# Mixture-of-experts stage: token gathers per four experts, hidden-feature order of the expert weights, and the schedule of the down-weight loads

A Trainium2 kernel in raw Bass, reviewed for correctness before it was run.

## The reference

~~~python
import jax, jax.numpy as jnp
from jax import lax
import numpy as np
D_MODEL = 1024
BATCH = 1
SEQ = 256
DEPTH = 1
DEC_BATCH = 8
DEC_SEQ = 1
PAST_LEN = 1024
PAGE_SIZE = 128
R_HEADS = 4
R_DK = 128
R_DV = 256
R_CHUNK = 128
A_HEADS = 8
A_DH = 128
MOBA_BLOCK = 256
MOBA_TOPK = 3
Q_CHUNK = 64
ROPE_THETA = 10000.0
N_GROUPS = 4
EXPERTS_PER_GROUP = 8
N_EXPERTS = N_GROUPS * EXPERTS_PER_GROUP
D_EXPERT = 256
TOP_K_INNER = 2
EPS = 1e-6
R_QK_W = R_HEADS * R_DK
R_V_W = R_HEADS * R_DV
A_W = A_HEADS * A_DH
D_IN = 2 * R_QK_W + 2 * R_V_W + 3 * A_W + 2 * D_MODEL
kernel_name = 'retention_moba_hier_moe_step'
def rmsnorm(x, g):
    xf = x.astype(jnp.float32)
    y = xf * lax.rsqrt(jnp.mean(xf * xf, axis=-1, keepdims=True) + EPS)
    return (y * g.astype(jnp.float32)).astype(x.dtype)
def rope(x, pos):
    half = x.shape[-1] // 2
    inv = ROPE_THETA ** (-jnp.arange(half, dtype=jnp.float32) / half)
    ang = pos.astype(jnp.float32)[:, None] * inv[None, :]
    cos = jnp.cos(ang)[None, :, None, :]
    sin = jnp.sin(ang)[None, :, None, :]
    xf = x.astype(jnp.float32)
    x1, x2 = xf[..., :half], xf[..., half:]
    return jnp.concatenate([x1 * cos - x2 * sin, x2 * cos + x1 * sin], axis=-1).astype(x.dtype)
def project(h, w_in):
    z = jnp.einsum('bld,de->ble', h, w_in)
    sizes = (R_QK_W, R_QK_W, R_V_W, R_V_W, A_W, A_W, A_W, D_MODEL, D_MODEL)
    points = [sum(sizes[:i]) for i in range(1, len(sizes))]
    return jnp.split(z, points, axis=-1)
def retention_log_decay():
    return jnp.log(1.0 - 2.0 ** (-5.0 - jnp.arange(R_HEADS, dtype=jnp.float32)))
def retention_chunk(s, qkv):
    q, k, v = qkv
    L = q.shape[1]
    ld = retention_log_decay()
    i = jnp.arange(L, dtype=jnp.float32)
    diff = i[:, None] - i[None, :]
    dmask = jnp.where(diff >= 0, jnp.exp(ld[:, None, None] * jnp.maximum(diff, 0.0)), 0.0)
    qf, kf, vf = q.astype(jnp.float32), k.astype(jnp.float32), v.astype(jnp.float32)
    scores = jnp.einsum('bihd,bjhd->bhij', qf, kf) * dmask[None]
    inner = jnp.einsum('bhij,bjhe->bihe', scores, vf)
    cross = jnp.einsum('bihd,bhde->bihe', qf, s) * jnp.exp(ld[None, None, :, None] * (i + 1.0)[None, :, None, None])
    k_dec = kf * jnp.exp(ld[None, None, :, None] * (L - 1.0 - i)[None, :, None, None])
    s_new = s * jnp.exp(ld * L)[None, :, None, None] + jnp.einsum('bjhd,bjhe->bhde', k_dec, vf)
    return s_new, inner + cross
def retention(q, k, v, s0, chunk):
    B, L = q.shape[:2]
    nc = L // chunk
    def chunks(t):
        return t.reshape(B, nc, chunk, *t.shape[2:]).swapaxes(0, 1)
    s_fin, o = lax.scan(retention_chunk, s0, (chunks(q), chunks(k), chunks(v)))
    return s_fin, o.swapaxes(0, 1).reshape(B, L, R_HEADS, R_DV)
def retention_output(o, g):
    B, L = o.shape[:2]
    mu = jnp.mean(o, axis=-1, keepdims=True)
    var = jnp.mean(jnp.square(o - mu), axis=-1, keepdims=True)
    y = ((o - mu) * lax.rsqrt(var + EPS)).reshape(B, L, R_V_W)
    return (jax.nn.silu(g.astype(jnp.float32)) * y).astype(g.dtype)
def to_blocks(t):
    B, T, H, dh = t.shape
    nb = -(-T // MOBA_BLOCK)
    t = jnp.pad(t, ((0, 0), (0, nb * MOBA_BLOCK - T), (0, 0), (0, 0)))
    return t.reshape(B, nb, MOBA_BLOCK, H, dh).transpose(0, 3, 1, 2, 4)
def gather_blocks(blocks, idx):
    return jax.vmap(jax.vmap(lambda t, i: t[i]))(blocks, idx)
def moba_attend(q, kb, vb, kmean, q_pos):
    nb = kb.shape[2]
    own = q_pos // MOBA_BLOCK
    qf = q.astype(jnp.float32)
    gate = jnp.einsum('bhqd,bhnd->bhqn', qf, kmean)
    past = jnp.arange(nb)[None, :] < own[:, None]
    gate = jnp.where(past[None, None], gate, -jnp.inf)
    gval, gidx = lax.top_k(gate, min(MOBA_TOPK, nb))
    own_b = jnp.broadcast_to(own[None, None, :, None], gidx.shape[:-1] + (1,)).astype(gidx.dtype)
    idx = jnp.concatenate([gidx, own_b], axis=-1)
    ok = jnp.concatenate([jnp.isfinite(gval), jnp.ones(own_b.shape, dtype=bool)], axis=-1)
    kg = gather_blocks(kb, idx).astype(jnp.float32)
    vg = gather_blocks(vb, idx).astype(jnp.float32)
    key_pos = idx[..., None] * MOBA_BLOCK + jnp.arange(MOBA_BLOCK)
    mask = ok[..., None] & (key_pos <= q_pos[None, None, :, None, None])
    s = jnp.einsum('bhqd,bhqnkd->bhqnk', qf, kg)
    s = jnp.where(mask, s, -jnp.inf)
    sh = s.shape
    p = jax.nn.softmax(s.reshape(sh[:3] + (-1,)), axis=-1).reshape(sh)
    return jnp.einsum('bhqnk,bhqnkd->bhqd', p, vg).astype(q.dtype)
def moba(q, k_all, v_all, q_pos, q_chunk):
    B, L, H, dh = q.shape
    kb = to_blocks(k_all)
    vb = to_blocks(v_all)
    kmean = jnp.mean(kb.astype(jnp.float32), axis=3)
    nq = L // q_chunk
    qc = q.reshape(B, nq, q_chunk, H, dh).transpose(1, 0, 3, 2, 4)
    pc = q_pos.reshape(nq, q_chunk)
    o = lax.map(lambda a: moba_attend(a[0], kb, vb, kmean, a[1]), (qc, pc))
    return o.transpose(1, 0, 3, 2, 4).reshape(B, L, H * dh)
def token_mixers(h, pos, s0, k_past, v_past, r_chunk, q_chunk, w_in, w_ret_o, w_att_o, w_o):
    B, L, _ = h.shape
    rq, rk, rv, rg, aq, ak, av, gr, ga = project(h, w_in)
    rq = rope(rq.reshape(B, L, R_HEADS, R_DK), pos) * (R_DK ** -0.5)
    rk = rope(rk.reshape(B, L, R_HEADS, R_DK), pos)
    rv = rv.reshape(B, L, R_HEADS, R_DV)
    r_state, r_out = retention(rq, rk, rv, s0, r_chunk)
    ret = retention_output(r_out, rg)
    aq = rope(aq.reshape(B, L, A_HEADS, A_DH), pos) * (A_DH ** -0.5)
    ak = rope(ak.reshape(B, L, A_HEADS, A_DH), pos)
    av = av.reshape(B, L, A_HEADS, A_DH)
    if k_past is None:
        k_all, v_all = ak, av
    else:
        k_all = jnp.concatenate([k_past, ak.astype(k_past.dtype)], axis=1)
        v_all = jnp.concatenate([v_past, av.astype(v_past.dtype)], axis=1)
    att = moba(aq, k_all, v_all, pos, q_chunk)
    r = jnp.einsum('ble,ed->bld', ret, w_ret_o)
    a = jnp.einsum('ble,ed->bld', att, w_att_o)
    merged = jax.nn.sigmoid(gr) * r + jax.nn.sigmoid(ga) * a
    return jnp.einsum('bld,de->ble', merged, w_o), ak, av, r_state
def hier_moe(h, w_rg, b_rg, w_re, b_re, w_gate, w_up, w_down):
    glog = jnp.einsum('bld,dg->blg', h, w_rg).astype(jnp.float32) + b_rg.astype(jnp.float32)
    gprob = jax.nn.softmax(glog, axis=-1)
    g_idx = jnp.argmax(glog, axis=-1)
    g_w = jnp.max(gprob, axis=-1)
    elog = jnp.einsum('bld,dge->blge', h, w_re).astype(jnp.float32) + b_re.astype(jnp.float32)
    elog_sel = jnp.einsum('blge,blg->ble', elog, jax.nn.one_hot(g_idx, N_GROUPS, dtype=jnp.float32))
    ev, ei = lax.top_k(elog_sel, TOP_K_INNER)
    ew = jax.nn.softmax(ev, axis=-1)
    flat = g_idx[..., None] * EXPERTS_PER_GROUP + ei
    combine = jnp.sum(jax.nn.one_hot(flat, N_EXPERTS, dtype=jnp.float32) * (g_w[..., None] * ew)[..., None], axis=-2)
    a = jnp.einsum('bld,edf->blef', h, w_gate)
    u = jnp.einsum('bld,edf->blef', h, w_up)
    act = jax.nn.silu(a) * u * combine.astype(h.dtype)[..., None]
    return jnp.einsum('blef,efd->bld', act, w_down)
def setup_inputs(seed: int = 0) -> dict:
    key = jax.random.key(seed)
    ks = jax.random.split(key, 20)
    n_pages = PAST_LEN // PAGE_SIZE
    n_used = DEC_BATCH * n_pages
    n_pool = (n_used * 5 + 3) // 4
    perm = jax.random.permutation(ks[0], n_pool)
    page_table = perm[:n_used].reshape(DEC_BATCH, n_pages).astype(jnp.int32)
    f32 = jnp.float32
    nrm = lambda k, shape, s: jax.random.normal(k, shape, f32) * s
    return {
        'x_prompt': nrm(ks[1], (BATCH, SEQ, D_MODEL), 1.0),
        'x_sample': nrm(ks[2], (DEC_BATCH, DEC_SEQ, D_MODEL), 1.0),
        'cache_k': nrm(ks[3], (DEPTH, n_pool, PAGE_SIZE, A_HEADS, A_DH), 1.0),
        'cache_v': nrm(ks[4], (DEPTH, n_pool, PAGE_SIZE, A_HEADS, A_DH), 1.0),
        'state_ret': nrm(ks[5], (DEPTH, DEC_BATCH, R_HEADS, R_DK, R_DV), 0.1),
        'page_table': page_table,
        'norm_mix': 1.0 + nrm(ks[6], (DEPTH, D_MODEL), 0.02),
        'w_in': nrm(ks[7], (DEPTH, D_MODEL, D_IN), D_MODEL ** -0.5),
        'w_ret_o': nrm(ks[8], (DEPTH, R_V_W, D_MODEL), R_V_W ** -0.5),
        'w_att_o': nrm(ks[9], (DEPTH, A_W, D_MODEL), A_W ** -0.5),
        'w_o': nrm(ks[10], (DEPTH, D_MODEL, D_MODEL), D_MODEL ** -0.5),
        'norm_ffn': 1.0 + nrm(ks[11], (DEPTH, D_MODEL), 0.02),
        'w_router_group': nrm(ks[12], (DEPTH, D_MODEL, N_GROUPS), D_MODEL ** -0.5),
        'b_router_group': nrm(ks[13], (DEPTH, N_GROUPS), 0.01),
        'w_router_expert': nrm(ks[14], (DEPTH, D_MODEL, N_GROUPS, EXPERTS_PER_GROUP), D_MODEL ** -0.5),
        'b_router_expert': nrm(ks[15], (DEPTH, N_GROUPS, EXPERTS_PER_GROUP), 0.01),
        'w_gate': nrm(ks[16], (DEPTH, N_EXPERTS, D_MODEL, D_EXPERT), D_MODEL ** -0.5),
        'w_up': nrm(ks[17], (DEPTH, N_EXPERTS, D_MODEL, D_EXPERT), D_MODEL ** -0.5),
        'w_down': nrm(ks[18], (DEPTH, N_EXPERTS, D_EXPERT, D_MODEL), D_EXPERT ** -0.5),
        'norm_final': 1.0 + nrm(ks[19], (D_MODEL,), 0.02),
    }
def reference(x_prompt, x_sample, cache_k, cache_v, state_ret, page_table, norm_mix, w_in, w_ret_o,
              w_att_o, w_o, norm_ffn, w_router_group, b_router_group, w_router_expert, b_router_expert,
              w_gate, w_up, w_down, norm_final):
    B, S, _ = x_prompt.shape
    DB, DS, _ = x_sample.shape
    past_len = page_table.shape[1] * PAGE_SIZE
    pos_p = jnp.arange(S, dtype=jnp.int32)
    pos_s = past_len + jnp.arange(DS, dtype=jnp.int32)
    yp, ys = x_prompt, x_sample
    kp_l, vp_l, rp_l, ks_l, vs_l, rs_l = [], [], [], [], [], []
    for l in range(DEPTH):
        hp = rmsnorm(yp, norm_mix[l])
        s0 = jnp.zeros((B, R_HEADS, R_DK, R_DV), jnp.float32)
        mp, kp, vp, rp = token_mixers(hp, pos_p, s0, None, None, R_CHUNK, Q_CHUNK,
                                      w_in[l], w_ret_o[l], w_att_o[l], w_o[l])
        yp = yp + mp
        yp = yp + hier_moe(rmsnorm(yp, norm_ffn[l]), w_router_group[l], b_router_group[l],
                           w_router_expert[l], b_router_expert[l], w_gate[l], w_up[l], w_down[l])
        k_past = cache_k[l][page_table].reshape(DB, past_len, A_HEADS, A_DH)
        v_past = cache_v[l][page_table].reshape(DB, past_len, A_HEADS, A_DH)
        hs = rmsnorm(ys, norm_mix[l])
        ms, kn, vn, rn = token_mixers(hs, pos_s, state_ret[l].astype(jnp.float32), k_past, v_past, DS, DS,
                                      w_in[l], w_ret_o[l], w_att_o[l], w_o[l])
        ys = ys + ms
        ys = ys + hier_moe(rmsnorm(ys, norm_ffn[l]), w_router_group[l], b_router_group[l],
                           w_router_expert[l], b_router_expert[l], w_gate[l], w_up[l], w_down[l])
        kp_l.append(kp)
        vp_l.append(vp)
        rp_l.append(rp.astype(x_prompt.dtype))
        ks_l.append(kn.astype(cache_k.dtype))
        vs_l.append(vn.astype(cache_v.dtype))
        rs_l.append(rn.astype(state_ret.dtype))
    y_prompt = rmsnorm(yp, norm_final)
    y_sample = rmsnorm(ys, norm_final)
    k_prompt = jnp.stack(kp_l)
    v_prompt = jnp.stack(vp_l)
    ret_prompt = jnp.stack(rp_l)
    k_sample = jnp.stack(ks_l)
    v_sample = jnp.stack(vs_l)
    ret_sample = jnp.stack(rs_l)
    return (y_prompt, y_sample, k_prompt, v_prompt, ret_prompt, k_sample, v_sample, ret_sample)
_drawn_inputs = setup_inputs
def setup_inputs(seed=0):
    import zlib
    import numpy as np
    out = dict(_drawn_inputs(seed))
    spreads = {}
    factors = {'b_router_group': 8.0, 'b_router_expert': 5.99, 'norm_final': 2.826}
    for name, (base, spread) in spreads.items():
        noise = np.random.default_rng([zlib.crc32(name.encode()), seed]).standard_normal(out[name].shape)
        drawn = base * np.exp(spread * noise) if base else spread * noise
        out[name] = __import__('jax').numpy.asarray(drawn.astype(out[name].dtype))
    for name, factor in factors.items():
        out[name] = (out[name] * factor).astype(out[name].dtype)
    return out
~~~

## The kernel before

This version passed the check below.

Parts that the change does not touch are left out, as marked.

~~~python
from contextlib import ExitStack
import numpy as np
import concourse.bass as bass
from concourse import mybir
from concourse.alu_op_type import AluOpType as ALU
ACT = mybir.ActivationFunctionType
AX = mybir.AxisListType
F32 = mybir.dt.float32
I32 = mybir.dt.int32
P = 128
DM = 1024
KT = DM // P
S = 256
NB = 8
T = S + NB
RH, RDV = 4, 256
AH, DH = 8, 128
PAST = 1024
NPG = PAST // P
NPOOL = 80
G, EPG = 4, 8
NE = G * EPG
DE = 256
FB = DE // P
CAP = 32
TILES = P // CAP
NPAIR = NE // 2
NQUAD = NE // 4
ADD_AT = {(q, half): 4 * q + 6 + half + 2 * (q == 0) for q in range(NQUAD - 2) for half in range(2)}
EDGES = (T - 1) // CAP
XT = (2 * T) // (CAP + 1)
NT = NE + XT
BIG = 1.0e30
NOWHERE = 4096
SETS = 7
EPS = 1e-6
TOPK = 3
ROWS = (P, P, NB)
_WIDTHS = [("ident", P), ("ones", P), ("upper", P), ("causal", 3 * P), ("rmask", RH * P), ("rdec", RH * P),
# ... lines 40 to 45 left out
CW = _at
def shape_constants():
    c = np.zeros((P, CW), np.float32)
    def put(name, value, rows=P):
        a, b = COL[name]
        c[:rows, a:b] = np.asarray(value, np.float32).reshape(-1, b - a)
# ... lines 52 to 60 left out
    put("rdec", np.tile(np.exp(ld[:, None] * (i + 1)).reshape(1, -1), (P, 1)))
# ... lines 62 to 67 left out
    put("edge", np.tile(CAP * np.arange(1, EDGES + 1) - 0.5, (P, 1)))
    put("slot", np.tile(np.arange(CAP), (P, 1)))
    put("order", np.tile(64 - np.arange(NE), (P, 1)))
    put("val", i[:, None] + np.array([[T * k + P * t - NOWHERE for k in range(2) for t in range(3)]]))
    put("tile", np.tile(np.arange(XT), (P, 1)))
    put("diag", np.tile(np.eye(NB).reshape(1, -1), (P, 1)))
    put("own", np.tile(np.eye(AH), (NB, 1)), NB * AH)
    n, m = np.meshgrid(np.arange(4), np.arange(4), indexing="ij")
    put("before", np.tile((m < n).reshape(1, -1), (P, 1)))
    put("after", np.tile((m > n).reshape(1, -1), (P, 1)))
    put("spread", np.repeat(np.eye(NB), AH, 1), NB)
    return c
LD = [float(np.log(1.0 - 2.0 ** (-5.0 - h))) for h in range(RH)]
RING = 6
UC = 256
N_IN = 8192 // UC
N_ATT, N_RET, N_GATE = 12, 12, 8
N_O = DM // UC
N_V = NB * NPG // 2
V_SOON = 4
V_ORDER = [*range(4, 12), *range(4), *range(12, 32)]
V_POS = {k: i for i, k in enumerate(V_ORDER)}
RET_AFTER = {3: 1, 15: 2, 25: 3}
KRING = 4
# ... lines 92 to 101 left out
UNITS = unit_order()
AT = {u: i for i, u in enumerate(UNITS)}
U_MOE = len(UNITS)
# ... lines 105 to 122 left out
M_ROWS = 40
ROTATED = [*range(16), *range(24, 32)]
ROW_JOBS = [*range(24), *range(28, M_ROWS)]
N_ROWS = len(ROW_JOBS)
def row_jobs(m):
    return [(j, q) for j, q in enumerate(ROW_JOBS) if q + (2 if q in ROTATED else 1) == m]
SAMPLE_OUT_AT = (51, 52, 53, 54, 56, 57, 59, 60)
SAMPLE_AT = (49, 50, 52, 53, 55, 56, 58, 59)
def build(nc, x_prompt, x_sample, cache_k, cache_v, state_ret, page_table, norm_mix, w_in, w_ret_o, w_att_o,
# ... lines 132 to 134 left out
    with ctx:
        def sb(name, shape, dt=F32):
            return ctx.enter_context(nc.sbuf_tensor(name, shape, dt))
        def pb(name, shape):
            return ctx.enter_context(nc.psum_tensor(name, shape, F32))
        def sem(name):
            return ctx.enter_context(nc.semaphore(name))
        q_rows = nc.dram_tensor("q_rows", [NB, DM], F32, kind="Internal").ap()
        v_rows = nc.dram_tensor("v_rows", [NB, DM], F32, kind="Internal").ap()
        h2_rows = nc.dram_tensor("h2_rows", [T, DM], F32, kind="Internal").ap()
# ... lines 145 to 238 left out
        r_at = [0]
        def small(rows, *dims):
            w = int(np.prod(dims))
            ap = rt[0:rows, r_at[0]:r_at[0] + w]
# ... lines 243 to 265 left out
        accs = [bps, mps]
        def cc(name, rows=P):
            a, b = COL[name]
            return cst[0:rows, a:b]
        ident, ones, upper = cc("ident"), cc("ones"), cc("upper")
        (s_x, s_const, s_tab, s_router_in) = map(sem, ("x_in", "const_in", "page_table_in", "router_in"))
# ... lines 272 to 290 left out
            "d_S", "d_O", "d_mul", "d_N", "d_X", "d_Xc", "d_qm"))
        st_in = [sem(f"st_in{i}") for i in range(3)]
        st_out = [sem(f"st_out{i}") for i in range(3)]
        f_S, f_mx, f_ex, f_P, f_PT, f_PTc, f_att, f_new, f_nT = map(sem, (
            "f_S", "f_mx", "f_ex", "f_P", "f_PT", "f_PTc", "f_att", "f_new", "f_nT"))
        m_done, h2_out, pw_zero, f_vo, f_own = map(sem, ("m_done", "h2_out", "pw_zero", "f_vo", "f_own"))
        x_T, x_Tc, y_T, wr_done, l_T, l_Tc, t_log, h2_root = map(sem, (
            "x_T", "x_T_copied", "y_T", "router_scaled", "logits_T", "logits_T_copied", "t_log", "h2_root"))
        y_sq, t_oh, t_pos, t_lhs, t_idx, t_e2 = map(sem, (
            "y_square", "t_oh", "t_pos", "t_lhs", "t_idx", "t_e2"))
        t_exp, t_tabs = map(sem, (
            "t_exp", "t_tabs"))
        x_in2 = [sem(f"xg_in{i}") for i in range(2)]
        e_T, e_Tc, e_GU, e_sg, e_ac, e_H, e_Hc, e_D, e_Dc = map(sem, (
            "e_T", "e_Tc", "e_GU", "e_sg", "e_ac", "e_H", "e_Hc", "e_D", "e_Dc"))
        e_pick, e_pickT, e_pickTc, e_S, e_Sc, e_C = map(sem, ("e_pick", "e_pickT", "e_pickTc", "e_S", "e_Sc", "e_C"))
        gu_in = [sem(f"gate_up_in{i}") for i in range(SETS)]
        d_in = [sem(f"down_in{i}") for i in range(SETS)]
        o_w, d_last, past_wait = map(sem, ("o_w", "down_last", "past_wait"))
        o_x = [sem(f"o_x{t}") for t in range(3)]
        f_sq, f_gained, f_root, e_selx = map(sem, ("final_square", "final_gained", "final_root", "e_selx"))
        fgain, residual_read, half_sum, f_again = map(sem, ("fgain", "residual_read", "half_sum", "final_square_again"))
        block = ctx.enter_context(nc.Block())
        @block.sync
        def _(sp):
# ... lines 316 to 319 left out
            def slot_free(n):
# ... lines 321 to 323 left out
                if kind == "v":
                    sp.wait_ge(v_used, V_POS[j] + 1)
                else:
                    sp.wait_ge(z_ready, 2 * (j + 1 + {"in": 0, "ret_o": N_IN, "att_o": N_IN + N_O, "w_o": N_IN + 2 * N_O}[kind]))
            def unit(n, out, src):
                slot_free(n)
                sp.dma_start(out, src).then_inc(slot_in[n % RING], 16)
            def col_unit(n, w, c, inner):
                src = w.rearrange("(p k) c -> p k c", k=KT) if inner else w.rearrange("(k p) c -> p k c", p=P)
                unit(n, ring[n % RING][:, :].rearrange("p (k c) -> p k c", k=KT), src[:, :, c:c + UC])
            def key_page(p):
# ... lines 335 to 346 left out
                sp.dma_start(kpage[p % KRING][:, :],
                             cache_k[0, bass.ds(pid, 1)].rearrange("o s h d -> (o s) (h d)")).then_inc(k_in[p % KRING], 16)
            def value_pages(j, out, signal):
                for k in range(2):
                    pid = sp.value_load(ptab[0:1, 2 * j + k:2 * j + k + 1], min_val=0, max_val=NPOOL - 1)
                    sp.dma_start(out[:, DM * k:DM * (k + 1)],
                                 cache_v[0, bass.ds(pid, 1)].rearrange("o s h d -> (o s) (h d)")).then_inc(signal, 16)
            def gate_up_in(b, e):
                for a, w in enumerate((w_gate, w_up)):
                    sp.dma_start(gate_up_w[b][:, a, :],
                                 w[0, bass.ds(e, 1)].rearrange("o (p k) f -> p (o k f)", k=KT)).then_inc(gu_in[b], 16)
            for n, (kind, j) in enumerate(UNITS):
                if kind == "in":
# ... lines 360 to 362 left out
                elif kind == "v":
                    slot_free(n)
                    value_pages(j, ring[n % RING], slot_in[n % RING])
                else:
                    if (kind, j) == ("w_o", 2):
                        for b, k in ((2, 1), (3, 3)):
                            sp.wait_ge(v_used, V_POS[k] + 1)
                            gate_up_in(b, b)
                    col_unit(n, {"ret_o": w_ret_o, "att_o": w_att_o, "w_o": w_o}[kind][0], UC * j, False)
                if n == RING:
                    for p in range(NB * NPG):
                        key_page(p)
                        if p == 53:
                            sp.wait_ge(f_nT, 1)
                            sp.wait_ge(out_done, 96)
                            sp.wait_ge(v_out, 16)
                            for j in (2, 3):
                                value_pages(j, v_soon[j], v_soon_in[j])
                    for j in range(2):
                        sp.wait_ge(page_done, NB * NPG - 2 + 2 * j)
                        value_pages(j, v_soon[j], v_soon_in[j])
            def down_in(b, e):
                sp.dma_start(down_w[b].rearrange("p (f n) -> p f n", f=FB),
                             w_down[0, bass.ds(e, 1)].rearrange("o (f p) n -> p (o f) n", p=P)).then_inc(d_in[b], 16)
            sp.wait_ge(f_att, 1)
            gate_up_in(4, 4)
            slot_free(U_MOE)
            slot_free(U_MOE + 1)
            gate_up_in(0, 0)
            sp.wait_ge(m_done, 8)
            down_in(2, 2)
            slot_free(U_MOE + 2)
            down_in(0, 0)
            gate_up_in(6, 6)
            sp.wait_ge(z_ready, 2 * (N_IN + 2 * N_O))
            gate_up_in(5, 5)
# ... lines 399 to 405 left out
            down_in(3, 3)
            sp.wait_ge(l_T, 1)
            down_in(4, 4)
            sp.wait_ge(h2_out, 48)
            down_in(5, 5)
            def next_down(e):
                sp.wait_ge(e_D, 2 * ((e - SETS) // 4 + 1))
                down_in(e % SETS, e)
            downs = SETS
            for e in range(SETS, NE):
                sp.wait_ge(e_GU, e + 1 - SETS)
                gate_up_in(e % SETS, e)
                while downs <= min(e - (4 if e < 16 else 2), NE - 5):
                    next_down(downs)
                    downs += 1
            for e in range(downs, NE - 4):
                next_down(e)
            sp.wait_ge(e_D, 2 * ((NE - 2 - SETS) // 4 + 1))
            sp.wait_ge(residual_read, 1)
            for half, signals in enumerate((d_in, None)):
                for e in range(NE - 4, NE):
                    sp.dma_start(down_of(e).rearrange("p (f n) -> p f n", f=FB)[:, :, 512 * half:512 * (half + 1)],
                                 w_down[0, bass.ds(e, 1), :, 512 * half:512 * (half + 1)].rearrange("o (f p) n -> p (o f) n", p=P)
                                 ).then_inc(signals[e % SETS] if signals else d_last, 16)
            sp.wait_ge(t_exp, 1)
            extra = sp.value_load(texp_i[0:1, XT:XT + 1], min_val=0, max_val=XT)
            with sp.If(extra > 0):
                with sp.Fori(0, XT // 2) as j:
                    for a in range(2):
                        ex = sp.value_load(texp_i[0:1, bass.ds(j * 2 + a, 1)], min_val=0, max_val=NE - 1)
                        sp.wait_ge(e_GU, j * 2 + (NE + a - 1))
                        gate_up_in(a, ex)
                        sp.wait_ge(e_D, j * 4 + (2 * NQUAD + 2 * a))
                        down_in(a, ex)
                sp.wait_ge(e_GU, NE + XT)
            sp.wait_ge(e_GU, NE)
            sp.dma_start(gain[:, :], norm_final.rearrange("(o d) -> o d", o=1).partition_broadcast(P)
# ... lines 443 to 448 left out
        def _(pool):
            link_n = [0]
            def link(ins):
                link_n[0] += 1
                ins.then_inc(pchain, 1)
                pool.wait_ge(pchain, link_n[0])
            def rotate(i):
# ... lines 456 to 461 left out
            for lo, hi in ((0, 584), (648, DM)):
                link(pool.memset(rows_b[:, lo:hi], 0.0))
            pool.dma_start(wr[:, :, G:G + NE], w_re[0].rearrange("(k p) g e -> p k (g e)", p=P)).then_inc(s_wre, 16)
            pool.wait_ge(s_const, 16)
# ... lines 466 to 500 left out
                                   .rearrange("p o d -> p (o d)")).then_inc(vb_in[b % 2][c], 16)
                if b >= 1:
                    state_out(b - 1)
                if 2 <= b < NB - 1:
                    pool.wait_ge(st_out[(b - 2) % 3], 16 * ((b - 2) // 3 + 1))
                    pool.wait_ge(d_O, b - 1)
                    state_in(b + 1)
            state_out(NB - 1)
            pool.wait_ge(r_X, RH)
            pool.memset(pw, 0.0).then_inc(pw_zero, 1)
            pool.wait_ge(h2_out, 48)
            pool.wait_ge(t_idx, 1)
            def gather(par, rows, col):
                pool.indirect_dma_start(out=rows, out_offset=None, in_=h2_rows,
                                        in_offset=bass.IndirectOffsetOnAxis(ap=col, axis=0),
                                        bounds_check=T - 1, oob_is_err=False).then_inc(x_in2[par], 16)
            for p in range(NPAIR):
                if p >= 2:
                    pool.wait_ge(e_T, p - 1)
                gather(p % 2, xg[p % 2], tidx_i[0:2 * CAP, p:p + 1])
            base = link_n[0]
            pool.wait_ge(t_exp, 1)
            extra = pool.value_load(texp_i[0:1, XT:XT + 1], min_val=0, max_val=XT)
            pool.wait_ge(t_idx, 2)
            with pool.If(extra > 0):
                with pool.Fori(0, XT) as j:
                    pool.wait_ge(e_T, j + NPAIR)
                    pool.tensor_copy(tcol[:, 0:1], tidx_i[:, bass.ds(j + NE, 1)]).then_inc(pchain, 1)
                    pool.wait_ge(pchain, j + (base + 1))
                    pool.sem_inc(past_wait, 1)
                    gather(0, xg[0][0:CAP, :], tcol[0:CAP, 0:1])
                pool.wait_ge(e_Sc, 2 * NQUAD + 2 * XT)
            pool.wait_ge(e_Sc, 2 * NQUAD)
            pool.wait_ge(fgain, 16)
            pool.tensor_tensor(fbuf[1][0:NB, 0:512], xs[0:NB, 2, 0:512], gain[0:NB, 0:512], ALU.mult).then_inc(f_gained, 1)
            pool.wait_ge(f_root, 1)
            pool.wait_ge(f_gained, 1)
            pool.tensor_scalar(fsam[:, 0:512], fbuf[1][0:NB, 0:512], st[0:NB, 11:12], None, ALU.mult).then_inc(o_x[2], 1)
            pool.wait_ge(out_done, 16 * 6)
            for i in range(3):
                pool.wait_ge(st_out[i], 16 * len(range(i, NB, 3)))
        @block.scalar
        def _(act):
# ... lines 544 to 550 left out
            chain = [0]
            def link(ins):
                chain[0] += 1
                ins.then_inc(acts, 1)
                act.wait_ge(acts, chain[0])
            def copy(out, in_):
# ... lines 557 to 672 left out
            for p in range(NPG):
                copy(pw_own[p], bps[:, 64 * p:64 * (p + 1)].rearrange("p (b h) -> p b h", b=NB)).then_inc(f_PTc, 1)
            for i in range(3):
                act.wait_ge(st_out[i], 16 * len(range(i, NB, 3)))
# ... lines 677 to 698 left out
            act.wait_ge(l_T, 1)
            copy(lgs[:, :], bps[0:G + NE, 0:T]).then_inc(l_Tc, 1)
            act.wait_ge(h2_root, 1)
            for t, r in enumerate(ROWS):
# ... lines 703 to 705 left out
            act.activation(tex1, tex1, ACT.Exp).then_inc(t_e2, 1)
            def silu(par, n):
                act.wait_ge(e_GU, n)
                act.activation(hid[par], nps[par][:, 0:64], ACT.Silu).then_inc(e_sg, 1)
            def h_copy(par, q, i, n, used):
                act.wait_ge(e_H, n)
                if used is not None:
                    act.wait_ge(e_D, used)
                copy(acT[q % 2][:, 64 * i:64 * (i + 1)], nps[par][:, 256:256 + FB * CAP]).then_inc(e_Hc, 1)
            def y_copy(bank, rows, half, n):
                act.wait_ge(e_D, n)
                copy(ysb[rows, 512 * half:512 * (half + 1)], bank[rows, :]).then_inc(e_Dc, 1)
            def pick_copy(q, rows, n):
                act.wait_ge(e_pickT, n)
                copy(pickT[q % 2][0:rows, :], zps[0][0:rows, 0:T]).then_inc(e_pickTc, 1)
            for e in range(NE):
                silu(e % 2, e + 1)
# ... lines 723 to 763 left out
        def _(pe):
            pe.wait_ge(s_ident, 16)
            def tr(out, in_, rows):
                return pe.transpose(out, in_, ident[0:rows, 0:rows])
            def all_tiles(ps, src, k):
# ... lines 769 to 820 left out
            def a_stage(h, k):
                if k == 3:
# ... lines 823 to 829 left out
                    pe.matmul(mps[:, 128:256], v0, pT[:, 128:256], start=True, stop=False)
                    pe.matmul(mps[:, 128:256], v1, pT[:, 256:384], start=False, stop=True).then_inc(a_O, 1)
                if k == 1:
                    pe.wait_ge(rope_done, 16)
# ... lines 834 to 967 left out
            for p in range(NPG):
                tr(bps[:, 64 * p:64 * (p + 1)], sc64[:, P * p:P * (p + 1)], 64)
            pe.matmul(bps[:, 512:576], ones[0:64, :], dcol, start=True, stop=True).then_inc(f_PT, 1)
            ret_out(1)
            pe.wait_ge(f_PTc, NPG)
# ... lines 973 to 992 left out
            def logits(k):
                pe.wait_ge(y_T, k + 1)
                mm = pe.matmul(bps[0:G + NE, 0:T], wr[:, k, :], xT[:, k, :], start=(k == 0), stop=(k == KT - 1))
                if k == KT - 1:
                    mm.then_inc(l_T, 1)
            for n in range(N_O):
                for fb in range(2):
                    m = 80 + 2 * n + fb
                    k = 2 * n + fb
                    if k < 2:
                        pe.wait_ge(z_free[m % 2], (m - 48) // 2)
                    else:
                        pe.wait_ge(zt_done, 48 + k - 1)
                    features(AT["w_o", n], fb, m, mT)
# ... lines 1007 to 1011 left out
            pe.wait_ge(l_Tc, 1)
            for t, r in enumerate(ROWS):
                mm = tr(bps[0:r, 512 + 64 * t:512 + 64 * t + G + NE], lgs[:, P * t:P * t + r], G + NE)
            mm.then_inc(t_log, 1)
            pe.wait_ge(t_oh, 1)
            pe.matmul(mps[:, 0:3 * NE], upper, oh, start=True, stop=False, skip_group_check=True)
            pe.matmul(mps[:, NE:3 * NE], ones, oh[:, 0:1, :].to_broadcast([P, 2, NE]), start=False, stop=False, skip_group_check=True)
            pe.matmul(mps[:, 2 * NE:3 * NE], ones, oh[:, 1, :], start=False, stop=True, skip_group_check=True).then_inc(t_pos, 1)
            def row_table(out, a, b):
                for q in range(6):
                    r = ROWS[q % 3]
                    for c in range(TILES):
                        mm = pe.matmul(out[CAP * c:CAP * (c + 1), :], a[0:r, q, :], b[0:r, q, :], start=(q == 0), stop=(q == 5),
                                       tile_position=(0, CAP * c), skip_group_check=True)
                mm.then_inc(t_tabs, 1)
            pe.wait_ge(t_lhs, 2)
            row_table(bps[:, 768:768 + NE], onA, onB)
            for t, r in enumerate(ROWS):
                mm = pe.matmul(mps[0:NE, 512:513], oh[0:r, t, :], ones[0:r, 0:1], start=(t == 0), stop=(t == 2))
            mm.then_inc(t_pos, 1)
            def tile_base():
                pe.wait_ge(t_lhs, 3)
                pe.matmul(mps[:, 640:640 + NE], xcnt_b, upper[0:NE, 0:NE], start=True, stop=True)
                pe.matmul(mps[:, 704:705], xcnt_b, ones[0:NE, 0:1], start=True, stop=True).then_inc(t_pos, 1)
            def tile_rows():
                pe.wait_ge(t_lhs, 4)
                row_table(bps[:, 768:768 + XT], xA, xB)
            def x_tr(par, x_value, copied, picked, rows):
                if copied is not None:
                    pe.wait_ge(e_Tc, copied)
                if picked is not None:
                    pe.wait_ge(e_pickTc, picked)
                pe.wait_ge(x_in2[par], x_value)
                pe.sem_inc(past_wait, 1)
                for k in range(KT):
                    at = slice(2 * CAP * par, 2 * CAP * par + rows)
                    mm = pe.transpose(zps[0][:, 2 * CAP * k:2 * CAP * k + rows], xg[par][0:rows, k:DM:KT], ident[at, at])
                mm.then_inc(e_T, 1)
            def gate_up(par, x, b, x_copied, landed):
                pe.wait_ge(e_Tc, x_copied)
                pe.wait_ge(gu_in[b], landed)
                w = gate_up_w[b].rearrange("p a (k f) -> p a k f", k=KT)
                for k in range(KT):
                    for q in range(TILES):
                        f = P * (q % 2) + 64 * (q // 2)
                        mm = pe.matmul(nps[par][CAP * q:CAP * (q + 1), 0:P].rearrange("p (a f) -> p a f", a=2),
                                       x[:, 2 * CAP * k:2 * CAP * k + CAP], w[:, :, k, f:f + 64], start=(k == 0), stop=(k == KT - 1),
                                       tile_position=(0, CAP * q), skip_group_check=True)
                mm.then_inc(e_GU, 1)
            def h_tr(par, n):
                pe.wait_ge(e_ac, n)
                pe.sem_inc(past_wait, 1)
                for h in range(2):
                    at = slice(64 * h, 64 * (h + 1))
                    mm = pe.matmul(nps[par][at, 256:256 + 64], hid[par][at, :], ident[at, at], start=True, stop=True,
                                   tile_position=(64 * h, 64 * h))
                mm.then_inc(e_H, 1)
            def down(bank, q, experts, half, h_copied):
                pe.wait_ge(e_Hc, h_copied)
                for b, landed, _ in experts:
                    pe.wait_ge(d_in[b], landed)
                pe.sem_inc(past_wait, 1)
                for f in range(FB):
                    for i, (_, _, w) in enumerate(experts):
                        mm = pe.matmul(bank[CAP * i:CAP * (i + 1), 0:512], acT[q % 2][:, 64 * i + CAP * f:64 * i + CAP * (f + 1)],
                                       w.rearrange("p (f n) -> p f n", f=FB)[:, f, 512 * half:512 * (half + 1)],
                                       start=(f == 0), stop=(f == FB - 1), tile_position=(0, CAP * i), skip_group_check=True)
                mm.then_inc(e_D, 1)
            def pick_turn(q, rows, n, x_copied):
                pe.wait_ge(e_pick, n)
                pe.wait_ge(e_Tc, x_copied)
                pe.sem_inc(past_wait, 1)
                for t, r in enumerate(ROWS):
                    mm = tr(zps[0][0:rows, P * t:P * t + r], pick[q % 2][0:r, t, 0:rows], r)
                mm.then_inc(e_pickT, 1)
            def add_rows(t, q, half, rows):
                return pe.matmul(accs[t][:, 512 * half:512 * (half + 1)], pickT[q % 2][0:rows, P * t:P * (t + 1)],
                                 ysb[0:rows, 512 * half:512 * (half + 1)], start=False, stop=True, skip_group_check=True)
            def sample_rows(bank, q, half, rows):
                pe.matmul(bank[0:NB, :], pickT[q % 2][0:rows, S:T], ysb[0:rows, 512 * half:512 * (half + 1)],
                          start=True, stop=True).then_inc(e_S, 1)
            y_n, s_n = [0], [0]
# ... lines 1094 to 1114 left out
            def quad_down(q, half):
# ... lines 1116 to 1119 left out
                if turned_bank:
                    pe.wait_ge(e_Tc, NPAIR)
                elif y_n[0] and not last:
                    pe.wait_ge(e_Dc, y_n[0])
# ... lines 1124 to 1130 left out
            for e in range(NE):
# ... lines 1132 to 1143 left out
                if e % 4 == 2:
                    pick_turn(e // 4, P, e // 4 + 1, min(e // 2 + 2, NPAIR))
                for (q, half), at in ADD_AT.items():
                    if at == e:
                        quad_half(q, half)
                if e == 2:
# ... lines 1150 to 1159 left out
            add_rows(0, q, 0, P).then_inc(half_sum, 1)
            add_rows(1, q, 0, P).then_inc(half_sum, 1)
            quad_down(q, 1)
            pe.wait_ge(e_Dc, 2 * NQUAD)
            sample_rows(nps[1], q, 1, P)
            add_rows(0, q, 1, P).then_inc(e_C, 1)
            add_rows(1, q, 1, P).then_inc(e_C, 1)
            pe.wait_ge(t_exp, 1)
            extra = pe.value_load(texp_i[0:1, XT:XT + 1], min_val=0, max_val=XT)
            with pe.If(extra > 0):
                with pe.Fori(0, XT // 2) as j:
                    for a in range(2):
                        x_tr(0, j * 32 + 16 * (a + NPAIR // 2 + 1), j * 2 + (a + NPAIR), j * 2 + (a + NQUAD), CAP)
                        gate_up(0, xgT[0], a, j * 2 + (a + NPAIR + 1), j * 32 + 32 * (-(-NE // SETS) + 1))
                        h_tr(0, j * 2 + (a + NE + 1))
                        pick_turn(0, CAP, j * 2 + (a + NQUAD + 1), j * 2 + (a + NPAIR + 1))
                        pe.wait_ge(e_Sc, j * 4 + (2 * a + 2 * NQUAD))
                        for half in range(2):
                            if half:
                                pe.wait_ge(e_Dc, j * 4 + (2 * a + 2 * NQUAD + 1))
                            down(zps[1], 0, [(a, j * 16 + 16 * (-(-NE // SETS) + 1), down_w[a])], half, j * 2 + (a + NE + 1))
                        pe.wait_ge(e_pickTc, j * 2 + (a + NQUAD + 1))
                        pe.wait_ge(e_Dc, j * 4 + (2 * a + 2 * NQUAD + 2))
                        pe.sem_inc(past_wait, 1)
                        for half in range(2):
# ... lines 1185 to 1190 left out
        def _(v):
            chain = [0]
            def link(ins):
                chain[0] += 1
                ins.then_inc(dve, 1)
                v.wait_ge(dve, chain[0])
            def roots(y, x, t):
# ... lines 1198 to 1217 left out
            for k in range(KT):
                v.wait_ge(hT_done, k + 1)
                v.tensor_tensor(hT[:, k, :], hT[:, k, :], bps[:, 0:T], ALU.mult).then_inc(h_ready, 1)
            v.wait_ge(s_const, 16)
            pages = 0
            def page(p):
# ... lines 1224 to 1227 left out
                for h in range(AH):
                    kh = kpage[p % KRING][:, P * h:P * (h + 1)]
                    ins = v.tensor_tensor_reduce(kh, kh, qb[b % 2][:, P * h:P * (h + 1)], 1.0, 0.0, ALU.mult, ALU.add,
                                                 scores[:, pg, AH * b + h:AH * b + h + 1])
                ins.then_inc(page_done, 1)
            def a_max(h):
                v.wait_ge(a_S, h + 1)
# ... lines 1235 to 1246 left out
            def own_score():
                v.wait_ge(n_done, 2 * 16)
                for h in range(AH):
                    kh = krow[0:NB, P * h:P * (h + 1)]
                    ins = v.tensor_tensor_reduce(zdec[:, 3 * DM + P * h:3 * DM + P * (h + 1)], qrow[0:NB, P * h:P * (h + 1)], kh,
                                                 1.0, 0.0, ALU.mult, ALU.add, sn8[:, h:h + 1])
                ins.then_inc(f_nT, 1)
            def r_mask(r):
                lo, hi = (bps[:, 0:512], bps[:, 512:1024]) if r % 2 == 0 else (nps[0][:, :], nps[1][:, :])
# ... lines 1256 to 1288 left out
            def sample_mask():
# ... lines 1290 to 1292 left out
                for h in range(RH):
                    ins = v.tensor_tensor(qmask[:, h, :, 0:NB], rqT[h][:, S:T].unsqueeze(1).to_broadcast([P, NB, NB]),
                                          cc("diag").rearrange("p (a b) -> p a b", a=NB), ALU.mult)
                ins.then_inc(d_qm, 1)
            def sample_state(b):
                v.wait_ge(rope_done, len(ROTATED))
# ... lines 1299 to 1428 left out
            for t, r in enumerate(ROWS):
                ins = v.scalar_tensor_tensor(out=lg[0:r, t, :], in0=bps[0:r, 512 + 64 * t:512 + 64 * t + G + NE],
                                             scalar=st[0:r, 9 + t:10 + t], in1=brt[0:r, :], op0=ALU.mult, op1=ALU.add)
            link(ins)
            def first_max(vals, w, mx, diff, tmp, hot):
                shape = [P, 3, w]
# ... lines 1435 to 1451 left out
            v.sem_inc(t_lhs, 1)
            link(v.tensor_tensor(onB, oh12, cc("val").unsqueeze(2).to_broadcast([P, 6, NE]), ALU.mult))
            v.wait_ge(t_pos, 1)
            pos = mps[:, 0:3 * NE].rearrange("p (t e) -> p t e", t=3)
            for k in range(2):
                ins = v.tensor_tensor(prod[:, 3 * k:3 * k + 3, :], oh12[:, 3 * k:3 * k + 3, :], pos, ALU.mult)
            link(ins)
            link(v.tensor_reduce(pos6, prod, AX.X, ALU.add))
            link(v.tensor_tensor(onA, cc("slot").unsqueeze(1).to_broadcast([P, 6, CAP]),
                                 pos6.unsqueeze(2).to_broadcast([P, 6, CAP]), ALU.is_equal))
            v.sem_inc(t_lhs, 1)
            def rows_from(table, rows, lo, hi):
                d, w = dest[rows, lo:hi], wrap[rows, lo:hi]
                link(v.tensor_scalar(d, table, float(NOWHERE), None, ALU.add))
                return d, w
            v.wait_ge(t_tabs, 1)
            d, w = rows_from(bps[0:2 * CAP, 768:768 + NE], slice(0, 2 * CAP), 0, NE)
            link(v.tensor_scalar(w, d, T - 0.5, -float(T), ALU.is_gt, ALU.mult))
            for i in range(2):
                at = slice(CAP * i, CAP * (i + 1))
                ins = v.tensor_tensor(tidx_i[at, 0:NPAIR], w[at, i:NE:2], d[at, i:NE:2], ALU.add)
            link(ins)
            v.sem_inc(t_idx, 1)
            d, w = rows_from(bps[:, 768:768 + NE], slice(0, P), 0, NE)
            def token_weights():
                v.wait_ge(t_e2, 1)
                link(v.tensor_reduce(gsum, tex1[:, :, 0:G], AX.X, ALU.add))
                link(v.reciprocal(gsum, gsum))
                link(v.tensor_scalar(wsum, tex1[:, :, G], 1.0, None, ALU.add))
                link(v.reciprocal(wsum, wsum))
                link(v.tensor_tensor(wk[:, 0, :], wsum, gsum, ALU.mult))
                link(v.tensor_tensor(wk[:, 1, :], wk[:, 0, :], tex1[:, :, G], ALU.mult))
                shape = [P, 3, NE]
                v.tensor_copy(posE, mps[:, 0:3 * NE].rearrange("p (t e) -> p t e", t=3))
                v.tensor_tensor(wide, oh1, wk[:, 0, :].unsqueeze(2).to_broadcast(shape), ALU.mult)
                link(v.tensor_tensor(wide2, oh2, wk[:, 1, :].unsqueeze(2).to_broadcast(shape), ALU.mult))
# ... lines 1488 to 1496 left out
            def tile_tables():
                v.wait_ge(t_pos, 3)
                link(v.tensor_copy(xbase, mps[:, 640:640 + NE]))
                link(v.tensor_copy(xexp[:, XT:XT + 1], mps[0:1, 704:705]))
                link(v.tensor_tensor(prod, oh12, xbase.unsqueeze(1).to_broadcast([P, 6, NE]), ALU.mult))
                link(v.tensor_reduce(base6, prod, AX.X, ALU.add))
# ... lines 1503 to 1508 left out
                link(v.tensor_scalar(tile6, tile6, -1.0, None, ALU.add))
                link(v.tensor_tensor(xB, cc("tile").unsqueeze(1).to_broadcast([P, 6, XT]),
                                     tile6.unsqueeze(2).to_broadcast([P, 6, XT]), ALU.is_equal))
                for k in range(2):
# ... lines 1513 to 1527 left out
            def tile_rows():
# ... lines 1529 to 1532 left out
                v.sem_inc(t_idx, 1)
            def x_copy(par, n, rows):
                v.wait_ge(e_T, n)
                v.tensor_tensor(xgT[par].rearrange("p (k s) -> p k s", k=KT)[:, :, 0:rows],
                                zps[0][:, :].rearrange("p (k s) -> p k s", k=KT)[:, :, 0:rows],
                                fT[:, :].unsqueeze(2).to_broadcast([P, KT, rows]), ALU.mult).then_inc(e_Tc, 1)
            def hidden(par, n):
                v.wait_ge(e_sg, n)
                v.tensor_tensor(hid[par], hid[par], nps[par][:, 64:128], ALU.mult).then_inc(e_ac, 1)
            def pick_rows(q):
                if q >= 2:
# ... lines 1544 to 1550 left out
            def sample_add(bank, half, n):
                v.wait_ge(e_S, n)
                at = xs[0:NB, 2, 512 * half:512 * (half + 1)]
                v.tensor_tensor(at, at, bank[0:NB, :], ALU.add).then_inc(e_Sc, 1)
            x_copy(0, 1, 2 * CAP)
            for e in range(NE):
# ... lines 1557 to 1586 left out
            with v.If(extra > 0):
                with v.Fori(0, XT) as j:
# ... lines 1589 to 1592 left out
                    shape = [P, 6, CAP]
                    v.tensor_tensor(selx, xA, xBw[:, :, bass.ds(j, 1)].to_broadcast(shape), ALU.mult).then_inc(e_selx, 1)
                    v.wait_ge(e_selx, j + 1)
                    v.sem_inc(past_wait, 1)
# ... lines 1597 to 1601 left out
                    v.sem_inc(past_wait, 1)
                sample_square(0, 2 * NQUAD + 2 * XT).then_inc(f_again, 1)
                v.wait_ge(f_again, 3)
            v.wait_ge(fgain, 16)
# ... lines 1606 to 1619 left out
_IN = ["x_prompt", "x_sample", "cache_k", "cache_v", "state_ret", "page_table", "norm_mix", "w_in", "w_ret_o", "w_att_o",
       "w_o", "norm_ffn", "w_router_group", "b_router_group", "w_router_expert", "b_router_expert", "w_gate", "w_up",
       "w_down", "norm_final"]
_OUT = [(1, S, DM), (NB, 1, DM), (1, 1, S, AH, DH), (1, 1, S, AH, DH), (1, 1, RH, P, RDV), (1, NB, 1, AH, DH),
        (1, NB, 1, AH, DH), (1, NB, RH, P, RDV)]
def kernel(**inputs):
# ... lines 1626 to 1629 left out
    for name in _IN:
        a = np.ascontiguousarray(inputs[name])
        arrays["in_" + name] = a
        args.append(nc.dram_tensor("in_" + name, a.shape, mybir.dt.from_np(a.dtype), kind="ExternalInput").ap())
    arrays["shape_constants"] = shape_constants()
    args.append(nc.dram_tensor("shape_constants", [P, CW], F32, kind="ExternalInput").ap())
    for i, shape in enumerate(_OUT):
        args.append(nc.dram_tensor(f"out_{i}", list(shape), F32, kind="ExternalOutput").ap())
# ... lines 1638 to 1641 left out
~~~

## The change

The change gathers the tokens of four experts with one 128-row indirect DMA into `rows_b`, where two 64-row gathers stood before. One semaphore and an eight-column index table serve it. The down weights are loaded with hidden feature `2p + f` on partition `p`, so that each partition reads one contiguous run, and the gate/up matmuls take every second column to produce that order. The early down loads are queued one expert later, so that gate/up loads go ahead of them.

~~~diff
--- before.py
+++ after.py
@@ -299,9 +299,9 @@
         y_sq, t_oh, t_pos, t_lhs, t_idx, t_e2 = map(sem, (
             "y_square", "t_oh", "t_pos", "t_lhs", "t_idx", "t_e2"))
         t_exp, t_tabs = map(sem, (
             "t_exp", "t_tabs"))
-        x_in2 = [sem(f"xg_in{i}") for i in range(2)]
+        x_in2 = sem("xg_in")
         e_T, e_Tc, e_GU, e_sg, e_ac, e_H, e_Hc, e_D, e_Dc = map(sem, (
             "e_T", "e_Tc", "e_GU", "e_sg", "e_ac", "e_H", "e_Hc", "e_D", "e_Dc"))
         e_pick, e_pickT, e_pickTc, e_S, e_Sc, e_C = map(sem, ("e_pick", "e_pickT", "e_pickTc", "e_S", "e_Sc", "e_C"))
         gu_in = [sem(f"gate_up_in{i}") for i in range(SETS)]
@@ -381,10 +381,9 @@
                     for j in range(2):
                         sp.wait_ge(page_done, NB * NPG - 2 + 2 * j)
                         value_pages(j, v_soon[j], v_soon_in[j])
             def down_in(b, e):
-                sp.dma_start(down_w[b].rearrange("p (f n) -> p f n", f=FB),
-                             w_down[0, bass.ds(e, 1)].rearrange("o (f p) n -> p (o f) n", p=P)).then_inc(d_in[b], 16)
+                sp.dma_start(down_w[b], w_down[0, bass.ds(e, 1)].rearrange("o (p f) n -> p (o f n)", p=P)).then_inc(d_in[b], 16)
             sp.wait_ge(f_att, 1)
             gate_up_in(4, 4)
             slot_free(U_MOE)
             slot_free(U_MOE + 1)
@@ -414,9 +413,9 @@
             downs = SETS
             for e in range(SETS, NE):
                 sp.wait_ge(e_GU, e + 1 - SETS)
                 gate_up_in(e % SETS, e)
-                while downs <= min(e - (4 if e < 16 else 2), NE - 5):
+                while downs <= min(e - (5 if e < 16 else 2), NE - 5):
                     next_down(downs)
                     downs += 1
             for e in range(downs, NE - 4):
                 next_down(e)
@@ -424,9 +423,9 @@
             sp.wait_ge(residual_read, 1)
             for half, signals in enumerate((d_in, None)):
                 for e in range(NE - 4, NE):
                     sp.dma_start(down_of(e).rearrange("p (f n) -> p f n", f=FB)[:, :, 512 * half:512 * (half + 1)],
-                                 w_down[0, bass.ds(e, 1), :, 512 * half:512 * (half + 1)].rearrange("o (f p) n -> p (o f) n", p=P)
+                                 w_down[0, bass.ds(e, 1), :, 512 * half:512 * (half + 1)].rearrange("o (p f) n -> p (o f) n", p=P)
                                  ).then_inc(signals[e % SETS] if signals else d_last, 16)
             sp.wait_ge(t_exp, 1)
             extra = sp.value_load(texp_i[0:1, XT:XT + 1], min_val=0, max_val=XT)
             with sp.If(extra > 0):
@@ -509,16 +508,16 @@
             pool.wait_ge(r_X, RH)
             pool.memset(pw, 0.0).then_inc(pw_zero, 1)
             pool.wait_ge(h2_out, 48)
             pool.wait_ge(t_idx, 1)
-            def gather(par, rows, col):
+            def gather(rows, col):
                 pool.indirect_dma_start(out=rows, out_offset=None, in_=h2_rows,
                                         in_offset=bass.IndirectOffsetOnAxis(ap=col, axis=0),
-                                        bounds_check=T - 1, oob_is_err=False).then_inc(x_in2[par], 16)
-            for p in range(NPAIR):
-                if p >= 2:
-                    pool.wait_ge(e_T, p - 1)
-                gather(p % 2, xg[p % 2], tidx_i[0:2 * CAP, p:p + 1])
+                                        bounds_check=T - 1, oob_is_err=False).then_inc(x_in2, 16)
+            for q in range(NQUAD):
+                if q:
+                    pool.wait_ge(e_T, 2 * q)
+                gather(rows_b[:, :], tidx_i[:, q:q + 1])
             base = link_n[0]
             pool.wait_ge(t_exp, 1)
             extra = pool.value_load(texp_i[0:1, XT:XT + 1], min_val=0, max_val=XT)
             pool.wait_ge(t_idx, 2)
@@ -527,9 +526,9 @@
                     pool.wait_ge(e_T, j + NPAIR)
                     pool.tensor_copy(tcol[:, 0:1], tidx_i[:, bass.ds(j + NE, 1)]).then_inc(pchain, 1)
                     pool.wait_ge(pchain, j + (base + 1))
                     pool.sem_inc(past_wait, 1)
-                    gather(0, xg[0][0:CAP, :], tcol[0:CAP, 0:1])
+                    gather(xg[0][0:CAP, :], tcol[0:CAP, 0:1])
                 pool.wait_ge(e_Sc, 2 * NQUAD + 2 * XT)
             pool.wait_ge(e_Sc, 2 * NQUAD)
             pool.wait_ge(fgain, 16)
             pool.tensor_tensor(fbuf[1][0:NB, 0:512], xs[0:NB, 2, 0:512], gain[0:NB, 0:512], ALU.mult).then_inc(f_gained, 1)
@@ -1020,13 +1019,13 @@
             def row_table(out, a, b):
                 for q in range(6):
                     r = ROWS[q % 3]
                     for c in range(TILES):
-                        mm = pe.matmul(out[CAP * c:CAP * (c + 1), :], a[0:r, q, :], b[0:r, q, :], start=(q == 0), stop=(q == 5),
+                        mm = pe.matmul(out[CAP * c:CAP * (c + 1), :], a[0:r, q, :], b(r, q, c), start=(q == 0), stop=(q == 5),
                                        tile_position=(0, CAP * c), skip_group_check=True)
                 mm.then_inc(t_tabs, 1)
             pe.wait_ge(t_lhs, 2)
-            row_table(bps[:, 768:768 + NE], onA, onB)
+            row_table(bps[:, 768:768 + NQUAD], onA, lambda r, q, c: onB[0:r, q, c:NE:TILES])
             for t, r in enumerate(ROWS):
                 mm = pe.matmul(mps[0:NE, 512:513], oh[0:r, t, :], ones[0:r, 0:1], start=(t == 0), stop=(t == 2))
             mm.then_inc(t_pos, 1)
             def tile_base():
@@ -1034,15 +1033,15 @@
                 pe.matmul(mps[:, 640:640 + NE], xcnt_b, upper[0:NE, 0:NE], start=True, stop=True)
                 pe.matmul(mps[:, 704:705], xcnt_b, ones[0:NE, 0:1], start=True, stop=True).then_inc(t_pos, 1)
             def tile_rows():
                 pe.wait_ge(t_lhs, 4)
-                row_table(bps[:, 768:768 + XT], xA, xB)
+                row_table(bps[:, 768:768 + XT], xA, lambda r, q, c: xB[0:r, q, :])
             def x_tr(par, x_value, copied, picked, rows):
                 if copied is not None:
                     pe.wait_ge(e_Tc, copied)
                 if picked is not None:
                     pe.wait_ge(e_pickTc, picked)
-                pe.wait_ge(x_in2[par], x_value)
+                pe.wait_ge(x_in2, x_value)
                 pe.sem_inc(past_wait, 1)
                 for k in range(KT):
                     at = slice(2 * CAP * par, 2 * CAP * par + rows)
                     mm = pe.transpose(zps[0][:, 2 * CAP * k:2 * CAP * k + rows], xg[par][0:rows, k:DM:KT], ident[at, at])
@@ -1052,11 +1051,11 @@
                 pe.wait_ge(gu_in[b], landed)
                 w = gate_up_w[b].rearrange("p a (k f) -> p a k f", k=KT)
                 for k in range(KT):
                     for q in range(TILES):
-                        f = P * (q % 2) + 64 * (q // 2)
+                        f = slice(q % 2 + P * (q // 2), P * (q // 2 + 1), 2)
                         mm = pe.matmul(nps[par][CAP * q:CAP * (q + 1), 0:P].rearrange("p (a f) -> p a f", a=2),
-                                       x[:, 2 * CAP * k:2 * CAP * k + CAP], w[:, :, k, f:f + 64], start=(k == 0), stop=(k == KT - 1),
+                                       x[:, 2 * CAP * k:2 * CAP * k + CAP], w[:, :, k, f], start=(k == 0), stop=(k == KT - 1),
                                        tile_position=(0, CAP * q), skip_group_check=True)
                 mm.then_inc(e_GU, 1)
             def h_tr(par, n):
                 pe.wait_ge(e_ac, n)
@@ -1168,9 +1167,9 @@
             extra = pe.value_load(texp_i[0:1, XT:XT + 1], min_val=0, max_val=XT)
             with pe.If(extra > 0):
                 with pe.Fori(0, XT // 2) as j:
                     for a in range(2):
-                        x_tr(0, j * 32 + 16 * (a + NPAIR // 2 + 1), j * 2 + (a + NPAIR), j * 2 + (a + NQUAD), CAP)
+                        x_tr(0, j * 32 + 16 * (a + NQUAD + 1), j * 2 + (a + NPAIR), j * 2 + (a + NQUAD), CAP)
                         gate_up(0, xgT[0], a, j * 2 + (a + NPAIR + 1), j * 32 + 32 * (-(-NE // SETS) + 1))
                         h_tr(0, j * 2 + (a + NE + 1))
                         pick_turn(0, CAP, j * 2 + (a + NQUAD + 1), j * 2 + (a + NPAIR + 1))
                         pe.wait_ge(e_Sc, j * 4 + (2 * a + 2 * NQUAD))
@@ -1464,16 +1463,12 @@
                 d, w = dest[rows, lo:hi], wrap[rows, lo:hi]
                 link(v.tensor_scalar(d, table, float(NOWHERE), None, ALU.add))
                 return d, w
             v.wait_ge(t_tabs, 1)
-            d, w = rows_from(bps[0:2 * CAP, 768:768 + NE], slice(0, 2 * CAP), 0, NE)
+            d, w = rows_from(bps[:, 768:768 + NQUAD], slice(0, P), 0, NQUAD)
             link(v.tensor_scalar(w, d, T - 0.5, -float(T), ALU.is_gt, ALU.mult))
-            for i in range(2):
-                at = slice(CAP * i, CAP * (i + 1))
-                ins = v.tensor_tensor(tidx_i[at, 0:NPAIR], w[at, i:NE:2], d[at, i:NE:2], ALU.add)
-            link(ins)
+            link(v.tensor_tensor(tidx_i[:, 0:NQUAD], w, d, ALU.add))
             v.sem_inc(t_idx, 1)
-            d, w = rows_from(bps[:, 768:768 + NE], slice(0, P), 0, NE)
             def token_weights():
                 v.wait_ge(t_e2, 1)
                 link(v.tensor_reduce(gsum, tex1[:, :, 0:G], AX.X, ALU.add))
                 link(v.reciprocal(gsum, gsum))
~~~

## The check

The check is the build for the chip, then a run in the instruction-level simulator with its race detector on. The run must end, and the outputs must be finite and agree with the reference within bounds. The ways it can end:

A. it passes
B. a data race: two accesses to the same memory (SBUF, PSUM or DRAM) that nothing orders, a PSUM bank conflict among them
C. a semaphore race: a wait that different increments can meet, or an increment or clear that is not ordered with a wait and can change what the wait sees
D. deadlock or hang: instructions wait on each other for ever, whether the build finds the cycle, the simulator stops, or the run times out
E. NaN or inf turns up in an output or on the way
F. wrong values: finite, but they differ from the reference by more than the check allows
G. a read of memory that was never written or still holds another tile's data, or an access out of bounds
H. the build refuses the kernel: no space, an operand or instruction that the hardware rules do not allow, or a check of the builder such as low-precision accumulation
I. the chip stops the program with an error

## The review, before the run

**Feature order (wrong values if it is off).** In `gate_up`, `slice(q % 2 + P * (q // 2), P * (q // 2 + 1), 2)` gives:
- q=0: 0,2..126
- q=1: 1,3..127
- q=2: 128..254
- q=3: 129..255

Each slice has 64 columns, so the `[P, 2, 64]` shape still matches the output view. `h_tr` moves row block q, column j to partition 64·(q//2)+j, columns 32·(q%2)+slot. Partition p and block f=q%2 therefore hold feature 128·(q//2)+2j+f = 2p+f.

`down_in` now reads `"o (p f) n -> p (o f n)"`, which is also row 2p+f. The split loads of the last four experts use `(p f)` too. The overflow loop goes through the same `down_in` and `gate_up`. The merge `(o f n)` is legal: f steps 1024 over n=1024, the same form as `gate_up_in`.

**Index table.** `row_table` puts `onB[0:r, q, c:NE:TILES]`, eight columns, on partitions 32c. Entry [32c+s, g] is thus expert 4g+c, slot s. Partitions 0–63 are pair 2g and 64–127 are pair 2g+1, which fits `x_tr`'s `ident[at, at]` with `at` starting at 64·par.

All 128×8 PSUM words are written before the vector engine reads them. Each column tile's `start` clears only its own quadrant (the Trainium skill, "PSUM — Partial Sum Buffer"). The later `tile_rows` reuses column 768 only after `t_lhs` reaches 4, after the linked read.

**Gather buffer.** `gather(rows_b[:, :], ...)` for q≥1 waits `e_T` ≥ 2q. Pairs 0..2q-1 are then transposed and both halves are free. The first gather keeps the old waits on `h2_out` and `t_idx`, which already covered both halves. Skipped rows keep finite data, as before.

`xg` is defined outside the shown text. The memset of `rows_b` and the identity slice both indicate that its two entries are the halves of `rows_b`.

**Semaphore `x_in2`.** Pair p used to be increment p//2+1 on its own semaphore. It now needs gather p//2+1 on the single one, so the threshold 16·(p//2+1) is the same and the unshown main-loop calls remain right. In the overflow loop the value is 16·(2j+a+9), after eight quad gathers.

Two DMAs sharing one semaphore in flight could meet a wait early (the Trainium skill, "DMA: Bandwidth & Descriptors"). Here gather q+1 waits for `e_T`, which the tensor engine raises only after its wait on gather q. At most one is in flight.

**Deadlock, gathers.** For q ≥ 1 Pool depends only on earlier `e_T`, and of the gathers each transposition needs none after its own; its waits on `e_Tc` and `e_pickTc` are unchanged. There is no cycle.

**Deadlock, down loads.**
- `down 7` moves from e=11 to e=12. By then gate/up 7–12 are issued, needing `e_GU` ≥ 6. It waits `e_D` ≥ 2, quad 0, whose second half stands at iteration 9 in `ADD_AT`.
- Downs 8–10 follow at e=13–15, also on `e_D` ≥ 2.
- Down 11 is issued at e=16 on `e_D` ≥ 4. That is quad 1, due by iteration 11 in `ADD_AT`, which needs downs 4–7, already issued.
- Downs 12–14 join at e=16, and down 15 at e=17 waits `e_D` ≥ 6 as before.
- The loop still ends with `downs` = 28.

**Removed vector work.** The second `rows_from(bps[:, 768:768 + NE], ...)` filled `dest[:, 0:NE]`. It computed no `w`, and no shown line reads its result. `pick` appears to be built from token-side positions and weights, and the overflow table has its own columns from `NE`. A hidden reader of the old `dest` would find unwritten or wrong contents. This is the place that deserves the least trust, though such a reader would have had to change with the new layout.

**Index publication.** `tidx_i[:, 0:NQUAD]` is written by a linked instruction before `t_idx`. The later overflow columns start at `NE`, so they do not touch columns the gathers read.

**Build rules.** Stepped moving operands already occur in the transposes, where `k:DM:KT` is used. `down_w[b]` is already handled as an access pattern. Tile positions are unchanged.

Chances: A 0.89, B 0.02, C 0.01, D 0.02, E 0.01, F 0.02, G 0.01, H 0.02, I 0.00.

Forecast: A

## The result

The version passed the check. It also gave the right result on a Trainium2 chip.

## Why

**Feature order.** The gate/up columns, the transposition and the down rows must name the same hidden feature. Column tile q takes `slice(q % 2 + P * (q // 2), P * (q // 2 + 1), 2)`, so its column m is feature 128·(q//2) + 2m + q%2. `h_tr` puts that column on partition p = 64·(q//2) + m, in 32-column block f = q%2. The feature there is therefore 2p + f.

`down_in` loads `"o (p f) n -> p (o f n)"`, which puts weight row 2p + f in the same place. Gate and up share the slice, so their product stays aligned. The overflow loop goes through the same helpers.

The last four experts are loaded by a separate statement, and it too became `"o (p f) n -> p (o f) n"`. Had that line kept `(f p)`, experts 28 to 31 would have given finite wrong values (not run).

**One buffer, one semaphore.** Gather q addresses all 128 rows, and for q ≥ 1 it first meets `pool.wait_ge(e_T, 2 * q)`. `x_tr` raises `e_T` once per pair, so pairs 0 to 2q−1 have left the buffer. A wait of 2q−1 would have let the DMA overwrite the upper half under a transposition (not run).

The same wait makes the shared `x_in2` safe. Pair 2q must pass its own wait on `x_in2` before it raises `e_T`, and gather q+1 waits for that. At most one gather is in flight, so its partial increments cannot complete another's count.

**Thresholds.** The change does not touch the main-loop `x_tr` calls, which are left out above. Pair p was the (p//2+1)-th increment on its old semaphore; now it needs gather number p//2+1 on the one semaphore. The value is the same. In the overflow loop `NQUAD + 1` equals the old `NPAIR // 2 + 1`: both are 9, since eight gathers come first. Sixteen in place of eight would have hung that loop whenever it is entered (not run).

**Index table.** `onB[0:r, q, c:NE:TILES]` gives column tile c the experts 4g + c, so row 32c + s of column g is slot s of expert 4g + c. Rows 0–63 are pair 2g and rows 64–127 pair 2g+1, which is what `at` in `x_tr` expects. Empty slots become 4096 − 264 = 3832, above `bounds_check=T - 1`, so they are skipped as before.

**Later down loads.** Expert 7's load is now queued after gate/up 12 and expert 11's after gate/up 16. Down 7 waits for `e_D` 2 and down 11 for `e_D` 4. By `ADD_AT`, quads 0 and 1 are due by expert steps 9 and 11, whose gate/up loads sit earlier in the sync stream. Quad 1 needs downs 4–7, which precede down 11. `downs` still ends at 28.

**What the evidence does not settle.** The pass shows that, in the run made, no left-out line depended on the deleted full-width fill of `dest` in a way the check could see. Whether that run entered the `extra > 0` loops is not stated, so the overflow thresholds rest on counting. The layout of `xg` over `rows_b` and the body of `quad_half` are left out; the pass agrees with the reading of both.

## On a chip

The result on a Trainium2 chip was right, so what a simulator pass leaves open here is mainly speed: no timing is shown for the larger gathers, the contiguous down loads or the stepped weights. The Trainium skill, "SBUF — State Buffer", wants at least two hits per 16-byte line, and every second fp32 column still gives two; beyond that, nothing shown measures a gain or a loss.

## The review in hindsight

The forecast was right. The deciding step was "Here gather q+1 waits for `e_T`, which the tensor engine raises only after its wait on gather q." It closes the suspicion of a shared DMA semaphore met early; reuse of the buffer while it is still read was closed by the count of 2q in the step on the gather buffer. The feature order was worked out to 2p + f on both sides, and the split loads of the last four experts were checked separately.

One step was weaker than it reads. "Stepped moving operands already occur in the transposes" cites `k:DM:KT`, but that line shows a stepped transposition input and not which operand streams. The formula for a transposition, `in.T @ identity`, would make the data the stationary one. The build accepted the step, so the conclusion held without that support.

The doubt about the deleted fill of `dest` was placed fairly: the shown lines could not close it, and the run did for the path it took.

## What to carry to other kernels

When a weight's row order changes, write the index formula for producer, transposition and consumer, and check every load statement, including separate ones for the last items. When several DMAs are moved onto one semaphore and each is waited for separately, not by their total, show that each is issued only after the one before is known to have landed in full, for example because a consumer or the issuer has waited for its full count, because partial increments of two DMAs in flight can meet one wait. When buffers are merged, recount both the reuse wait and every threshold, also in loops that may not run on the tested data.
